# A change to a kernel

A Trainium2 kernel in raw Bass for eight cores. Each change is traced through the code before it is run; then its result is given, and at the end why.

## The inputs

From the reference program:

~~~python
D_MODEL = 1024
BATCH = 1
SEQ = 1024
DEPTH = 1
SSM_EXPAND = 2
SSM_D_INNER = SSM_EXPAND * D_MODEL
SSM_HEAD_DIM = 64
SSM_HEADS = SSM_D_INNER // SSM_HEAD_DIM
SSM_GROUPS = 8
SSM_STATE = 128
SSM_CONV = 4
SSM_CHUNK = 256
SSM_XBC = SSM_D_INNER + 2 * SSM_GROUPS * SSM_STATE
SC_WIDTH = D_MODEL
SC_CONV = 3
D_IN_PROJ = SSM_D_INNER + SSM_XBC + SSM_HEADS + 4 * SC_WIDTH
SPLIT_Z = SSM_D_INNER
SPLIT_XBC = SPLIT_Z + SSM_XBC
SPLIT_DT = SPLIT_XBC + SSM_HEADS
SPLIT_SCB = SPLIT_DT + SC_WIDTH
SPLIT_SCC = SPLIT_SCB + SC_WIDTH
SPLIT_SCX = SPLIT_SCC + SC_WIDTH
N_BRANCH = 2
DN_ALPHA = (2 * DEPTH) ** 0.25
DN_BETA = (8 * DEPTH) ** -0.25
LN_EPS = 1e-5
RMS_EPS = 1e-5
DT_MIN = 1e-3
DT_MAX = 1e-1
kernel_name = "hybrid_ssd_shortconv_gated_merge"
_drawn_inputs = setup_inputs
def setup_inputs(seed: int = 0) -> dict:
    key = jax.random.key(seed)
    ks = jax.random.split(key, 20)
    f32 = jnp.float32
    nrm = lambda k, shape, sc: jax.random.normal(k, shape, f32) * sc
    u_dt = jax.random.uniform(ks[7], (DEPTH, SSM_HEADS), f32)
    dt0 = jnp.exp(u_dt * (math.log(DT_MAX) - math.log(DT_MIN)) + math.log(DT_MIN))
    dt_bias = dt0 + jnp.log(-jnp.expm1(-dt0))
    return {
        "x": nrm(ks[0], (BATCH, SEQ, D_MODEL), 1.0),
        "c": nrm(ks[1], (BATCH, D_MODEL), 1.0),
        "w_mod": nrm(ks[2], (DEPTH, D_MODEL, 3 * D_MODEL), 0.5 * D_MODEL ** -0.5),
        "b_mod": nrm(ks[3], (DEPTH, 3 * D_MODEL), 0.01),
        "w_in": nrm(ks[4], (DEPTH, D_MODEL, D_IN_PROJ), D_MODEL ** -0.5),
        "conv_ssm_w": nrm(ks[5], (DEPTH, SSM_CONV, SSM_XBC), SSM_CONV ** -0.5),
        "conv_ssm_b": nrm(ks[6], (DEPTH, SSM_XBC), 0.01),
        "dt_bias": dt_bias,
        "a_log": jnp.log(jax.random.uniform(ks[8], (DEPTH, SSM_HEADS), f32, 1.0, 16.0)),
        "d_skip": 1.0 + nrm(ks[9], (DEPTH, SSM_HEADS), 0.1),
        "ssm_norm_w": 1.0 + nrm(ks[10], (DEPTH, SSM_D_INNER), 0.1),
        "conv_sc_w": nrm(ks[11], (DEPTH, SC_CONV, SC_WIDTH), SC_CONV ** -0.5),
        "w_branch_a": nrm(ks[12], (DEPTH, SSM_D_INNER, D_MODEL), DN_BETA * SSM_D_INNER ** -0.5),
        "w_branch_b": nrm(ks[13], (DEPTH, SC_WIDTH, D_MODEL), DN_BETA * SC_WIDTH ** -0.5),
        "w_gate": nrm(ks[14], (DEPTH, D_MODEL, N_BRANCH * D_MODEL), D_MODEL ** -0.5),
        "b_gate": nrm(ks[15], (DEPTH, N_BRANCH * D_MODEL), 0.01),
        "w_out": nrm(ks[16], (DEPTH, D_MODEL, D_MODEL), DN_BETA * D_MODEL ** -0.5),
        "ln_g": 1.0 + nrm(ks[17], (DEPTH, D_MODEL), 0.1),
        "ln_b": nrm(ks[18], (DEPTH, D_MODEL), 0.01),
    }
def setup_inputs(seed=0):
    import zlib
    import numpy as np
    out = dict(_drawn_inputs(seed))
    spreads = {}
    factors = {'b_mod': 8.0,
     'conv_ssm_b': 8.0,
     'd_skip': 8.0,
     'ssm_norm_w': 6.386,
     'b_gate': 30.065,
     'ln_b': 5.848}
    for name, (base, spread) in spreads.items():
        noise = np.random.default_rng([zlib.crc32(name.encode()), seed]).standard_normal(out[name].shape)
        drawn = base * np.exp(spread * noise) if base else spread * noise
        out[name] = __import__('jax').numpy.asarray(drawn.astype(out[name].dtype))
    for name, factor in factors.items():
        out[name] = (out[name] * factor).astype(out[name].dtype)
    return out
~~~

## The kernel

This version passes the check below. Parts that the changes do not touch are left out, as marked.

~~~python
import numpy as np
import concourse.bass as bass
from concourse import mybir
F32 = mybir.dt.float32
F32R = mybir.dt.float32r
ALU = mybir.AluOpType
ACT = mybir.ActivationFunctionType
N_CORES = 8
P = 128
SEQ = 1024
D = 1024
KT = D // P
CH = SEQ // P
OWN = SEQ - P
HALF = 512
QUARTER = 256
INNER = 2 * D
GROUPS = 8
GW = INNER // GROUPS
HEADS = 32
HPG = HEADS // GROUPS
HD = INNER // HEADS
HALO = 4
WIN = P + HALO
LN_EPS = 1e-5
RMS_EPS = 1e-5
ALPHA = 2.0 ** 0.25
X_COL = INNER
B_COL = X_COL + INNER
C_COL = B_COL + GROUPS * P
DT_COL = C_COL + GROUPS * P
SCB_COL = DT_COL + HEADS
SCC_COL = SCB_COL + D
SCX_COL = SCC_COL + D
SCG_COL = SCX_COL + D
CONV_W = 0
CONV_B = CONV_W + 4 * 32
SC_W = CONV_B + 32
B_MOD = SC_W + 3 * 8
NORM_W = B_MOD + 16
C_VEC = NORM_W + 16
MASK = C_VEC + 8
N_PAR = MASK + CH
R_DTB, R_ALOG, R_DSKIP, R_GATE = 0, HEADS, 2 * HEADS, 3 * HEADS
R_MOD = R_GATE + 2 * D
R_LNG = R_MOD + D
R_LNB = R_LNG + D
R_C = R_LNB + D
N_ROWS = R_C + D
RAW, RING = 3, 5
TAIL_RAW = 4
AHEAD = RING - 1
CV = 2
X_BY_SCALAR = 5
MOD_RING = 2
WIN_RING = 3
LO_PARTS = 2
LO_COLS = HALF // LO_PARTS
def schedule():
    own = {
        3: ([("C", 1)], [("SG", 0)]), 4: ([("SCC", 1)], [("SCX", 1)]), 5: ([], [("SB", 0)]),
        6: ([("C", 2)], [("SG", 1)]), 7: ([("SCC", 2), ("WA", 0)], [("WA", 1), ("SCX", 2)]), 8: ([], [("Z", 1)]),
        9: ([("C", 3)], [("SB", 1)]), 10: ([("SCC", 3), ("WA", 2)], [("WA", 3), ("SCX", 3)]), 11: ([], [("GT", 2)]),
        12: ([("C", 4)], []), 13: ([("SCC", 4), ("WA", 4)], [("WA", 5), ("SCX", 4)]), 14: ([], [("Z", 2)]),
        15: ([("C", 5)], []), 16: ([("SCC", 5), ("WA", 6)], [("WA", 7), ("SCX", 5)]), 17: ([], [("GT", 3)]),
        18: ([("C", 6)], [("SCC", 6)]), 19: ([("SCC", 7), ("WA", 8)], [("WA", 9), ("SCX", 6)]), 20: ([], [("Z", 3)]),
        21: ([("WA", 10), ("C", 7)], [("SCX", 7), ("WA", 11)]), 22: ([], [("GT", 1)]),
    }
    gate_mods = {5: (0,), 7: (1,), 8: (2,), 10: (3,), 11: (4,), 13: (5,), 14: (6,), 16: (7,), 17: (8,)}
    between = {16: [("qT", 0)], 19: [("gate", 0)], 22: [("qT", 1)]}
    jobs = [("first", 0), ("lo", ("P", 2, 0)), ("tap", 0), ("tap", 1),
            ("dt", 0), ("conv", 0), ("conv", 1), ("P", 2), ("dtT", 0), ("Q", 2), ("T", 0),
            ("tap", 2), ("C", 0), ("SCC", 0), ("decay", 0), ("hi", ("P", 3, 0)),
            ("conv", 2), ("Z", 0), ("T", 1), ("SCX", 0)]
    for i in range(3, 3 * GROUPS - 1):
        g, r = divmod(i, 3)
        jobs += [("P", i)] + (between.get(i, []) if r else [("A", g - 1)]) + [("Q", i), ("T", i - 1), ("tap", i)]
        jobs += own[i][0] + [("conv", i)] + own[i][1]
        jobs += [("mod", m) for m in gate_mods.get(i, ())] + [(("state", "y", "yT")[r], g - 1)]
        jobs += [("rms", g - 1)] if r == 2 else []
    i, g = 3 * GROUPS - 1, GROUPS - 1
    jobs += [("rms", g - 1), ("P", i), ("yT", g - 1), ("Q", i), ("tap", i), ("hi", ("WA", 2 * g - 1, 0)), ("conv", i),
             ("T", i - 1), ("WA", 2 * g - 2), ("GT", 0), ("T", i), ("WA", 2 * g - 1), ("A", g),
             ("state", g), ("WB", 0), ("y", g), ("WB", 1), ("yT", g), ("rms", g), ("WB", 2), ("WA", 2 * g), ("mix", 0),
             ("WB", 3), ("mT", 0), ("WA", 2 * g + 1), ("mix", 1), ("WO", 0), ("mT", 1), ("WO", 2), ("WO", 1), ("WO", 3)]
    return jobs
WINDOWS = ("C", "SCC", "SCX")
N_UNITS = {"first": 2, "P": 1, "Z": 4, "SG": 4, "SB": 4, "GT": 4,
           "WB": 2, "WA": 1, "WO": 2}
WHOLE = ("WB", "WO")
N_TFILLS = {"dt": 2, "dtT": 1, "decay": 1, "T": 2, "A": 1, "state": 1, "y": 1, "yT": 1, "qT": 1, "mT": 1, "gate": 2}
N_OFILLS = {"C": 1, "SCC": 1, "SCX": 1, "Z": 1, "SG": 1, "SB": 1, "GT": 1, "WB": 1, "WA": 1, "WO": 1}
def numbered():
    unit, tfill, ofill = {}, {}, {}
    n = t = o = 0
    for job in schedule():
        unit[job], tfill[job], ofill[job] = n, t, o
        n += N_UNITS.get(job[0], 0)
        t += N_TFILLS.get(job[0], 0)
        if job[0] in ("WB", "WO") and job[1] % 2:
            ofill[job] = ofill[(job[0], job[1] - 1)]
        else:
            o += N_OFILLS.get(job[0], 0)
    return unit, tfill, ofill, n
def tile_kind(i):
    return divmod(i, 3)
def conv_tile(i):
    g, r = tile_kind(i)
    return 16 + g if r == 0 else 2 * g + r - 1
def build(nc, x, par_in, rows_in, w_mod, w_mod_gate, w_dt, w_units, w_windows, out):
    jobs = schedule()
    unit, tfill, ofill, n_units = numbered()
    vector_units = [unit[(i[0], i[1])] + i[2] for kind, i in jobs if kind == "lo"]
    whole_units = [unit[job] + k for job in jobs if job[0] in WHOLE for k in range(N_UNITS[job[0]])]
    def lo_by_vector(n):
        return n in vector_units
    def slot_before(n):
        return max(m for m in range(n % RING, n, RING) if m not in whole_units)
    def split_count(n):
        return sum(m not in whole_units for m in range(n + 1))
    def lo_value(n):
        return sum(lo_by_vector(m) == lo_by_vector(n) and m not in whole_units for m in range(n + 1))
    top = [1152]
    def place(name, shape, dt=F32, at=None):
        size = (4 * int(np.prod(shape[1:])) + 31) // 32 * 32
        where = top[0] if at is None else at
        if at is None:
            top[0] += size
        return nc.alloc_sbuf_tensor_at(name, shape, dt, offset=where)
# ... lines 130 to 138 left out
    cv = place("cv", [P, CV, SEQ])
    bt_at = top[0]
    bt = place("bt", [P, CH - 1, P])
    xw_at = top[0]
    xw = place("xw", [P, CH, GW])
    xt_at = top[0]
    xt = place("xt", [P, CH, D])
    sz = place("sz", [P, INNER], at=xt_at)
    tg = place("tg", [P, 2 * D], at=xt_at + 8192)
    ya = place("ya", [P, D], at=xt_at + 16384)
    q = place("q", [P, D], at=xt_at + 20480)
    acc_g = place("acc_g", [P, D], at=xt_at + 24576)
    v_sc = place("v_sc", [P, KT, P], at=xt_at + 28672)
    h_f = place("h_f", [P, KT, P])
    b_scale1 = place("b_scale1", [P, KT], at=xw_at + 7488)
# ... lines 154 to 170 left out
    uf = place("uf", [P, 2, SEQ], at=cv_at)
# ... lines 172 to 177 left out
    tz = place("tz", [P, HALF])
    ident = place("ident", [P, P])
    tri = place("tri", [P, P])
    strict = place("strict", [P, P])
    strict_r = place("strict_r", [P, P], F32R)
    ones = place("ones", [P, P])
    par = place("par", [P, N_PAR])
    mhalf = place("mhalf", [P, CH])
    ms = place("ms", [P, CH])
    heads_row = place("heads_row", [P, 3 * HEADS])
    exp_a = place("exp_a", [P, HEADS], at=xw_at + 7168)
    dt_m = place("dt_m", [P, CH, HEADS])
    a_t = place("a_t", [P, CH, HEADS], at=small_at + 9 * 1024)
# ... lines 191 to 212 left out
    x_own = place("x_own", [P, D], at=u_at + 8192)
    lng_b = place("lng_b", [P, D], at=u_at + 20480)
    lnb_b = place("lnb_b", [P, D], at=u_at + 28672)
    pair = [nc.alloc_psum_tensor(f"pair{k}", [P, SEQ], F32) for k in range(2)]
    tbs = nc.alloc_psum_tensor("tbs", [P, SEQ], F32)
    tb = [tbs[:, HALF * k:HALF * (k + 1)] for k in range(2)]
    ows = nc.alloc_psum_tensor("ows", [P, SEQ], F32)
    ow = [ows[:, HALF * k:HALF * (k + 1)] for k in range(2)]
    last_columns = tb[tfill[("mT", 0)] % 2][:, 0:QUARTER]
    S = nc.alloc_semaphore
    consts = S("consts")
    par_in_s, heads_in, wdt_in = S("par_in"), S("heads_in"), S("wdt_in")
    x_in = [S(f"x_in{k}") for k in range(CH)]
    mod_in = [S(f"mod_in{k}") for k in range(MOD_RING)]
    raw_in = [S(f"raw_in{k}") for k in range(RAW + TAIL_RAW)]
    win_in, win_used = [S(f"win_in{k}") for k in range(WIN_RING)], S("windows_multiplied")
    uwin_s = S("u_window_copied")
    hi_done, lo_pool, lo_vec = S("hi_done"), S("lo_by_pool"), S("lo_by_vector")
    wdt_hi_s, wdt_lo_s = S("wdt_hi_done"), S("wdt_lo_done")
    used = S("units_multiplied")
    t_filled, t_free = S("t_filled"), [S("t_free0"), S("t_free1")]
    o_free = [S("o_free0"), S("o_free1")]
    ln_s, var_s, root_s, rstd_s = S("ln_steps"), S("variance_and_eps"), S("inverse_root"), S("rstd_ready")
    xn_act, xn_vec, xn_pool = S("x_normed_act"), S("x_normed_vec"), S("x_normed_pool")
    sc_in, c_in, c_bank_s = [[S(f"w_sc_in{k}_{a}") for a in range(2)] for k in range(KT)], S("c_row_in"), S("c_broadcast")
    mod_ready, gate_s, b1_s = S("mod_ready"), S("gate_steps"), S("scale_bias_plus_one")
    x_filled, uf_s, um_s, uhi_s = S("x_filled"), S("u_written"), S("u_masked"), S("u_hi")
    ulo_pool, ulo_vec = S("u_lo_by_pool"), S("u_lo_by_vector")
    tap_s, conv_s, silu_s = S("first_tap"), S("taps_added"), S("tile_ready")
    dt_sum_s, dts, dta, exp_a_s = S("dt_parts_added"), S("dt_steps"), S("dt_act_steps"), S("exp_a_ready")
    bo_s = S("b_own_copied")
    c_s, c_ready, v_s = S("c_taps"), S("c_ready"), S("v_steps")
    am_s = S("am_ready")
# ... lines 246 to 249 left out
    bg_in, x_own_in, late_in, last_s = S("gate_block_bias_in"), S("x_own_in"), S("late_in"), S("last_columns")
# ... lines 251 to 253 left out
    GT_ORDER = [i for kind, i in jobs if kind == "GT"]
# ... lines 255 to 257 left out
    def raw_slot(n):
        m = n - tail
        if m < 0:
            return n % RAW
        turn = m % (RAW + TAIL_RAW)
        return RAW + turn if turn < TAIL_RAW else (tail - RAW + turn - TAIL_RAW) % RAW
    def raw_loads(n):
        return sum(raw_slot(m) == raw_slot(n) for m in range(n + 1))
    def raw_unit(n):
        slot = raw_slot(n)
        if slot < RAW:
            return raw[:, slot, :].rearrange("p (j c) -> p j c", j=2)
        return raw_tail[:, 2 * (slot - RAW):2 * (slot - RAW) + 2, 0:HALF]
    def hi_unit(n):
        return w_hi[:, n % RING, :].rearrange("p (j c) -> p j c", j=2)
    def lo_unit(n):
        return w_lo[:, n % RING, :].rearrange("p (j c) -> p j c", j=2)
    def last_unit(job):
        return unit[job] + N_UNITS[job[0]] - 1
    def wait_used(eng, job):
        eng.wait_ge(used, last_unit(job) + 1)
    def wait_window(eng, job):
        eng.wait_ge(win_used, win_count(job) + 1)
    def wait_t(eng, t):
        eng.wait_ge(t_filled, t + 1)
    def wait_t_read(eng, t):
        eng.wait_ge(t_free[t % 2], t // 2 + 1)
    def wait_o_read(eng, o):
        eng.wait_ge(o_free[o % 2], o // 2 + 1)
    def wait_lo(eng, n):
        eng.wait_ge(lo_vec if lo_by_vector(n) else lo_pool, lo_value(n))
    def x_bank(kt):
        return pair[1] if kt == 1 else tbs
    def u_steps(kt, h):
        return 2 * kt + h + 1
    def wait_u_lo(eng, kt):
        eng.wait_ge(ulo_pool, min(kt + 1, KT - 1))
        eng.wait_ge(ulo_vec, kt + 1 if kt < KT - 1 else KT + 1)
    def bg_of(k):
        return bg_last if k == len(GT_ORDER) - 1 else bg_row
    def heads_of(row, g, n=HPG, h0=0):
        return row[:, HPG * g + h0:HPG * g + h0 + n]
    with nc.Block() as block:
        @block.sync
        def _(sp):
            def load_gate_mod(m):
                if m >= MOD_RING:
                    sp.wait_ge(gate_s, m - MOD_RING + 1)
                if m < KT:
                    sp.dma_start(wm[:, m % MOD_RING, :], w_mod_gate[m]).then_inc(mod_in[m % MOD_RING], 16)
                else:
                    sp.dma_start(wm[0:1, m % MOD_RING, :], rows_in[0:1, R_MOD:R_MOD + D]).then_inc(mod_in[m % MOD_RING], 16)
            def load_unit(n):
                if tail <= n < tail + TAIL_RAW:
                    wait_used(sp, ("P", 3 * GROUPS - 1))
                elif n >= RAW:
                    before = n - (RAW + TAIL_RAW if n >= tail else RAW)
                    if before in whole_units:
                        sp.wait_ge(used, before + 1)
                    else:
                        wait_lo(sp, before)
                sp.dma_start(raw_unit(n), w_units[n].rearrange("p (j c) -> p j c", j=2)).then_inc(raw_in[raw_slot(n)], 16)
            def load_x(first, end):
                for c in range(first, end):
                    sp.dma_start(xt[:, c, :], x[P * c:P * (c + 1), :]).then_inc(x_in[c], 16)
            def load_mod(kt):
                for a in range(2):
                    sp.dma_start(w_sc[:, a, kt, :], w_mod[kt, a]).then_inc(sc_in[kt][a], 16)
            load_x(0, 2)
            sp.dma_start(par[:], par_in).then_inc(par_in_s, 16)
            sp.dma_start(c_row[:], rows_in[0:1, R_C:R_C + D]).then_inc(c_in, 16)
            load_x(2, CH)
            load_unit(0)
            load_mod(0)
            load_unit(1)
            for kt in range(1, KT):
                load_mod(kt)
            sp.dma_start(wdt_raw[:], w_dt).then_inc(wdt_in, 16)
            sp.dma_start(heads_row[:], rows_in[0:1, 0:R_GATE].partition_broadcast(P).rearrange("p a d -> p (a d)")
                         ).then_inc(heads_in, 16)
            def load_window(job):
                k = win_count(job)
                if k >= WIN_RING:
                    sp.wait_ge(win_used, k - WIN_RING + 1)
                sp.dma_start(w_win[:, k % WIN_RING, :], w_windows[k]).then_inc(win_in[k % WIN_RING], 16)
            gt_loaded = [0]
            def load_gate_bias():
                k = gt_loaded[0]
                gt_loaded[0] += 1
                if k == len(GT_ORDER) - 1:
                    sp.wait_ge(gate_s, KT + 1)
                elif k:
                    wait_o_read(sp, ofill[("GT", GT_ORDER[k - 1])])
                sp.dma_start(bg_of(k)[:],
                             rows_in[0:1, R_GATE + HALF * GT_ORDER[k]:R_GATE + HALF * (GT_ORDER[k] + 1)]
                             .partition_broadcast(P).rearrange("p a d -> p (a d)")).then_inc(bg_in, 16)
# ... lines 354 to 362 left out
            for n in range(2, n_units):
                for m in mod_at.get(n, []):
                    load_gate_mod(m)
                if n in gt_at:
                    load_gate_bias()
                if n == unit[("WO", 1)]:
                    wait_o_read(sp, ofill[("GT", 0)])
                    sp.dma_start(x_own[:], x[OWN:SEQ, :]).then_inc(x_own_in, 16)
                for job in win_at.get(n, []):
                    load_window(job)
                load_unit(n)
            for dst, r0 in ((lng_b, R_LNG), (lnb_b, R_LNB)):
                sp.dma_start(dst[:], rows_in[0:1, r0:r0 + D].partition_broadcast(P).rearrange("p a d -> p (a d)")
                             ).then_inc(late_in, 16)
            for b in range(2):
                h = slice(HALF * b, HALF * (b + 1))
                sp.wait_ge(fin_s, 12 + b)
                sp.dma_start(out[:, h], ob[:, h]).then_inc(out_s, 16)
            sp.wait_ge(out_s, 32)
        @block.scalar
        def _(act):
            a_ = nc.scalar
            split = [0]
            def split_hi(upto):
                while split[0] <= min(upto, n_units - 1):
                    n = split[0]
                    split[0] += 1
                    if n in whole_units:
                        continue
                    act.wait_ge(raw_in[raw_slot(n)], 16 * raw_loads(n))
                    if n >= RING:
                        act.wait_ge(used, slot_before(n) + 1)
                    a_.copy(hi_unit(n), raw_unit(n)).then_inc(hi_done, 1)
            def normalise(c):
                act.wait_ge(rstd_s, c // (CH // 2) + 1)
                a_.activation(xt[:, c, :], xt[:, c, :], ACT.Identity, bias=shift_x[:, c:c + 1],
                              scale=rstd[:, c:c + 1]).then_inc(xn_act, 1)
            def u_fill(kt):
                act.wait_ge(x_filled, kt + 1)
                act.wait_ge(mod_ready, 2 * kt + 2)
                if kt >= 2:
                    wait_u_lo(act, kt - 2)
                    act.wait_ge(uwin_s, kt - 1)
                for h in range(2):
                    hs = slice(HALF * h, HALF * (h + 1))
                    a_.activation(uf[:, kt % 2, hs], x_bank(kt)[:, hs], ACT.Identity, bias=shift[:, kt:kt + 1],
                                  scale=scale1[:, kt:kt + 1]).then_inc(uf_s, 1)
                for h in range(2):
                    hs = slice(HALF * h, HALF * (h + 1))
                    act.wait_ge(um_s, u_steps(kt, h))
                    a_.copy(u2[:, 0, kt, hs], uf[:, kt % 2, hs]).then_inc(uhi_s, 1)
                a_.copy(u_win[:, kt, :], uf[:, kt % 2, SEQ - WIN:SEQ]).then_inc(uwin_s, 1)
            for c in range(CH // 2):
                normalise(c)
            split_hi(0)
            for c in range(CH // 2, X_BY_SCALAR):
                normalise(c)
            split_hi(1)
            for kt in range(KT):
                u_fill(kt)
                if kt == KT - 1:
                    split_hi(2)
                    act.wait_ge(wdt_in, 16)
                    a_.copy(wdt[:, :, 0:HEADS], wdt_raw[:]).then_inc(wdt_hi_s, 1)
            for job in jobs:
# ... lines 428 to 433 left out
                elif kind == "dt":
                    act.wait_ge(heads_in, 16)
                    a_.activation(exp_a[:], heads_row[:, R_ALOG:R_ALOG + HEADS], ACT.Exp).then_inc(exp_a_s, 1)
                    for k in range(2):
# ... lines 438 to 440 left out
                elif kind == "tap":
# ... lines 442 to 449 left out
                    a_.activation(cv[:, i % CV, :], pair[i % 2][:], ACT.Identity,
                                  bias=par[:, CONV_B + ct:CONV_B + ct + 1],
                                  scale=par[:, 4 * ct + 3:4 * ct + 4]).then_inc(tap_s, 1)
                    if i == 1:
                        split_hi(unit[job] + 2)
# ... lines 455 to 506 left out
                elif kind == "yT":
# ... lines 508 to 510 left out
                    for j in range(2):
                        a_.activation(y_hi[:, j, :], tb[t % 2][:, P * j:P * (j + 1)], ACT.Copy,
                                      scale=par[:, NORM_W + 2 * i + j:NORM_W + 2 * i + j + 1]).then_inc(yhi_s, 1)
                elif kind == "rms":
                    act.wait_ge(comb_s, 4 * (i + 1))
# ... lines 516 to 527 left out
        def _(pool):
            g_ = nc.gpsimd
            g_.memset(mhalf[:], -0.5).then_inc(consts, 1)
            g_.memset(ones[:], 1.0).then_inc(consts, 1)
            pool.wait_ge(consts, 2)
            g_.affine_select(out=ident[:], in_=ones[:], compare_op=ALU.is_equal, fill=0.0, base=0,
                             pattern=[[-1, P]], channel_multiplier=1).then_inc(consts, 1)
            g_.affine_select(out=tri[:], in_=ones[:], compare_op=ALU.is_ge, fill=0.0, base=0,
                             pattern=[[1, P]], channel_multiplier=-1).then_inc(consts, 1)
            g_.affine_select(out=strict[:], in_=ones[:], compare_op=ALU.is_gt, fill=0.0, base=0,
                             pattern=[[-1, P]], channel_multiplier=1).then_inc(consts, 1)
            pool.wait_ge(consts, 5)
            g_.tensor_copy(strict_r[:], strict[:]).then_inc(consts, 1)
            g_.memset(eps[:], LN_EPS).then_inc(consts, 1)
            def split_lo(n):
                pool.wait_ge(hi_done, split_count(n))
                for j in range(2):
                    for h in range(LO_PARTS):
                        cs = slice(LO_COLS * h, LO_COLS * (h + 1))
                        last = g_.tensor_tensor(lo_unit(n)[:, j, cs], raw_unit(n)[:, j, cs], hi_unit(n)[:, j, cs],
                                                ALU.subtract)
                last.then_inc(lo_pool, 1)
            roots = [0]
            def inverse_root(out, var, scale, eps, root, done):
                roots[0] += 1
                g_.tensor_scalar(ms[:, 0:root], var, scale, eps, ALU.mult, ALU.add).then_inc(var_s, 1)
                pool.wait_ge(var_s, roots[0])
                g_.tensor_tensor(out, ms[:, 0:root], mhalf[:, 0:root], ALU.pow).then_inc(done, 1)
            def x_rstd(half):
                cs = slice(CH // 2 * half, CH // 2 * (half + 1))
                pool.wait_ge(ln_s, 3 * CH // 2 * (half + 1))
                inverse_root(rstd[:, cs], mv[:, cs, 1], 1.0, LN_EPS, CH // 2, root_s)
            def y_root(g):
                pool.wait_ge(sq_s, g + 1)
                inverse_root(y_rstd[:, g:g + 1], sq[:, g:g + 1], 1.0 / GW, RMS_EPS, 1, y_rstd_s)
            pool.wait_ge(par_in_s, 16)
            x_rstd(0)
            x_rstd(1)
            pool.wait_ge(rstd_s, 2)
            g_.tensor_scalar(xt[:, CH - 1, :], xt[:, CH - 1, :], rstd[:, CH - 1:CH], shift_x[:, CH - 1:CH], ALU.mult, ALU.add
                             ).then_inc(xn_pool, 1)
            def u_mask(kt):
                for h in range(2):
                    ends = uf[:, kt % 2, HALF * h:HALF * (h + 1)].rearrange("p (c n) -> p c n", c=4)[:, :, P - HALO:P]
                    mask = par[:, MASK + 4 * h:MASK + 4 * h + 4].unsqueeze(2).broadcast_to([P, 4, HALO])
                    pool.wait_ge(uf_s, u_steps(kt, h))
                    g_.tensor_tensor(ends, ends, mask, ALU.mult).then_inc(um_s, 1)
            def u_lo(kt):
                pool.wait_ge(uhi_s, u_steps(kt, 0))
                for part in range(LO_PARTS):
                    cs = slice(LO_COLS * part, LO_COLS * (part + 1))
                    last = g_.tensor_tensor(u2[:, 1, kt, cs], uf[:, kt % 2, cs], u2[:, 0, kt, cs], ALU.subtract)
                last.then_inc(ulo_pool, 1)
            split_lo(0)
            u_mask(0)
            split_lo(1)
            for kt in range(1, KT):
                u_mask(kt)
                u_lo(kt - 1)
            pool.wait_ge(wdt_hi_s, 1)
            g_.tensor_tensor(wdt[:, :, HEADS:2 * HEADS], wdt_raw[:], wdt[:, :, 0:HEADS], ALU.subtract).then_inc(wdt_lo_s, 1)
            am_at = {unit[("P", min(3 * g + 3, 3 * GROUPS - 1))]: g for g in range(GROUPS)}
            root_at = {unit[("WA", 2 * g)]: g for g in range(GROUPS - 2)}
            root_at[last_unit(("GT", 0))] = GROUPS - 2
            root_at[last_unit(("WB", 3))] = GROUPS - 1
            for n in range(2, n_units):
# ... lines 594 to 597 left out
                if n in am_at:
                    g = am_at[n]
                    pool.wait_ge(dts, 13)
                    wait_t(pool, tfill[("decay", 0)])
                    if g:
                        wait_t(pool, tfill[("A", g - 1)])
                    for am, a_own in ((am_hi, a_hi), (am_lo, a_lo)):
                        g_.tensor_tensor(am[:], tri[:].unsqueeze(1).broadcast_to([P, HPG, P]),
# ... lines 606 to 608 left out
        def _(dve):
            v = nc.vector
            def x_rstd(half):
                cs = slice(CH // 2 * half, CH // 2 * (half + 1))
                dve.wait_ge(root_s, half + 1)
                v.scalar_tensor_tensor(out=shift_x[:, cs], in0=mv[:, cs, 0], scalar=-1.0, in1=rstd[:, cs],
                                       op0=ALU.mult, op1=ALU.mult).then_inc(rstd_s, 1)
            def x_stats(c):
                dve.wait_ge(x_in[c], 16)
                if c >= 2:
                    dve.wait_ge(ln_s, 3 * (c - 1))
                for k in range(2):
                    v.bn_stats(stats[:, c % 2, k, :], xt[:, c, HALF * k:HALF * (k + 1)]).then_inc(ln_s, 1)
                dve.wait_ge(ln_s, 3 * c + 2)
                v.bn_aggr(mv[:, c, :], stats[:, c % 2, :, :].rearrange("p a b -> p (a b)")).then_inc(ln_s, 1)
            def add_mod(kt):
                if kt == 0:
                    dve.wait_ge(c_bank_s, 1)
                    dve.wait_ge(b1_s, 1)
                for a, start, total in ((0, par[:, B_MOD + kt:B_MOD + kt + 1], shift), (1, b_scale1[:, kt:kt + 1], scale1)):
                    dve.wait_ge(sc_in[kt][a], 16)
                    v.tensor_tensor_reduce(out=w_sc[:, a, kt, :], in0=w_sc[:, a, kt, :], in1=ows[:], scale=1.0, scalar=start,
                                           op0=ALU.mult, op1=ALU.add, accum_out=total[:, kt:kt + 1]).then_inc(mod_ready, 1)
            def add_gate_mod(m):
                dve.wait_ge(mod_in[m % MOD_RING], 16 * (m // MOD_RING + 1))
                rows = wm[:, m % MOD_RING, :]
                if m:
                    dve.wait_ge(gate_s, m)
                if m == 0:
                    v.tensor_scalar(acc_g[:], rows, par[:, C_VEC:C_VEC + 1], None, ALU.mult).then_inc(gate_s, 1)
                elif m < KT:
                    v.scalar_tensor_tensor(out=acc_g[:], in0=rows, scalar=par[:, C_VEC + m:C_VEC + m + 1], in1=acc_g[:],
                                           op0=ALU.mult, op1=ALU.add).then_inc(gate_s, 1)
                else:
                    v.tensor_tensor(acc_g[0:1, :], acc_g[0:1, :], rows[0:1, :], ALU.add).then_inc(gate_s, 1)
            def split_lo(n):
                dve.wait_ge(hi_done, split_count(n))
                v.tensor_tensor(lo_unit(n), raw_unit(n), hi_unit(n), ALU.subtract).then_inc(lo_vec, 1)
            for c in range(CH // 2 + 1):
                x_stats(c)
            x_rstd(0)
            dve.wait_ge(par_in_s, 16)
            v.tensor_scalar(b_scale1[:], par[:, B_MOD + KT:B_MOD + 2 * KT], 1.0, None, ALU.add).then_inc(b1_s, 1)
            for c in range(CH // 2 + 1, CH):
                x_stats(c)
            x_rstd(1)
            dve.wait_ge(rstd_s, 2)
            for c in range(X_BY_SCALAR, CH - 1):
                v.tensor_scalar(xt[:, c, :], xt[:, c, :], rstd[:, c:c + 1], shift_x[:, c:c + 1], ALU.mult, ALU.add
                                ).then_inc(xn_vec, 1)
            def u_lo(kt, h):
                hs = slice(HALF * h, HALF * (h + 1))
                dve.wait_ge(uhi_s, u_steps(kt, h))
                v.tensor_tensor(u2[:, 1, kt, hs], uf[:, kt % 2, hs], u2[:, 0, kt, hs], ALU.subtract).then_inc(ulo_vec, 1)
            add_mod(0)
            for kt in range(1, KT):
                add_mod(kt)
                u_lo(kt - 1, 1)
            for h in range(2):
                u_lo(KT - 1, h)
            def dt_steps(t):
                step = [0]
                def done(ins):
                    step[0] += 1
                    ins.then_inc(dts, 1)
                bias = heads_row[:, 0:HEADS].unsqueeze(1).broadcast_to([P, CH, HEADS])
                parts = tb[t % 2][:].rearrange("p (c a h) -> p c a h", c=CH, a=2)
                wait_t(dve, t)
                dve.wait_ge(heads_in, 16)
                v.tensor_tensor(dtv[0][:], parts[:, :, 0, :], bias, ALU.add).then_inc(dt_sum_s, 1)
                dve.wait_ge(dt_sum_s, 1)
                v.tensor_tensor(dtv[0][:], parts[:, :, 1, :], dtv[0][:], ALU.add).then_inc(t_free[t % 2], 1)
                wait_t_read(dve, t)
                done(v.scalar_tensor_tensor(out=dtv[1][:], in0=dtv[0][:], scalar=-1.0, in1=dtv[0][:],
# ... lines 683 to 710 left out
            for job in jobs:
                kind, i = job
                t, o = tfill[job], ofill[job]
                if kind == "conv":
                    tile, c4 = cv[:, i % CV, :], 4 * conv_tile(i)
                    dve.wait_ge(tap_s, i + 1)
                    for k in range(1, 4):
                        if k > 1:
                            dve.wait_ge(conv_s, 3 * i + k - 1)
                        v.scalar_tensor_tensor(out=tile[:, k:SEQ], in0=pair[i % 2][:, 0:SEQ - k],
                                               scalar=par[:, c4 + 3 - k:c4 + 4 - k], in1=tile[:, k:SEQ],
                                               op0=ALU.mult, op1=ALU.add).then_inc(conv_s, 1)
                elif kind == "mod":
                    add_gate_mod(i)
# ... lines 725 to 908 left out
        def _(pe):
            mm = nc.tensor.matmul
            tr = nc.tensor.transpose
            def three(bank, s_hi, s_lo, m_hi, m_lo, start, stop):
                mm(bank, s_hi, m_hi, start=start, stop=False)
                mm(bank, s_hi, m_lo, start=False, stop=False)
                return mm(bank, s_lo, m_hi, start=False, stop=stop)
            def tile_part(n, i, h, ks):
                s, hs = n % RING, slice(HALF * h, HALF * (h + 1))
                for k in ks:
                    f = slice(P * k, P * (k + 1))
                    last = three(pair[i % 2][:, hs], w_hi[:, s, f], w_lo[:, s, f], u2[:, 0, k, hs], u2[:, 1, k, hs],
                                 k == 0, k == KT - 1)
                return last
            def unit_block(bank, n, j, hi, lo):
                wait_lo(pe, n)
                for k in (2 * j, 2 * j + 1):
                    s, cs = n % RING, slice(HALF * (k % 2), HALF * (k % 2 + 1))
                    last = three(bank[:], hi[:, k, :], lo[:, k, :], w_hi[:, s, cs], w_lo[:, s, cs], k == 0, k == KT - 1)
                last.then_inc(used, 1)
            def whole_block(bank, n, j, rows):
                pe.wait_ge(raw_in[raw_slot(n)], 16 * raw_loads(n))
                for k in (2 * j, 2 * j + 1):
                    last = mm(bank[:], rows[:, k, :], raw_unit(n)[:, k % 2, :], start=k == 0, stop=k == KT - 1)
                last.then_inc(used, 1)
            def t_bank(t):
                if t >= 2:
                    wait_t_read(pe, t - 2)
                return tb[t % 2]
            def o_bank(o):
                if o >= 2:
                    wait_o_read(pe, o - 2)
                return ow[o % 2]
            def x_transposes(kt):
                for c in range(CH):
                    if kt >= 2 and c % 4 == 0:
                        pe.wait_ge(uf_s, u_steps(kt - 1 if kt > 2 else 0, c // 4))
                    if kt == 0 and c % 4 == 0:
                        pe.wait_ge(xn_act, X_BY_SCALAR if c else CH // 2)
                    if kt == 0 and X_BY_SCALAR <= c < CH - 1:
                        pe.wait_ge(xn_vec, c - X_BY_SCALAR + 1)
                    if kt == 0 and c == CH - 1:
                        pe.wait_ge(xn_pool, 1)
                    last = tr(x_bank(kt)[:, P * c:P * (c + 1)], xt[:, c, P * kt:P * (kt + 1)], ident[:])
                last.then_inc(x_filled, 1)
            def first_hi(n, k, lo_of_weights):
                f = slice(P * k, P * (k + 1))
                w = (w_lo if lo_of_weights else w_hi)[:, n % RING, f]
                for h in range(2):
                    hs = slice(HALF * h, HALF * (h + 1))
                    pe.wait_ge(uhi_s, u_steps(k, h))
                    mm(pair[n][:, hs], w, u2[:, 0, k, hs], start=k == 0 and not lo_of_weights, stop=False)
            def first_lo(n, k):
                f = slice(P * k, P * (k + 1))
                for h in range(2):
                    hs = slice(HALF * h, HALF * (h + 1))
                    last = mm(pair[n][:, hs], w_hi[:, n % RING, f], u2[:, 1, k, hs], start=False, stop=k == KT - 1)
                if k == KT - 1:
                    last.then_inc(used, 1)
# ... lines 968 to 973 left out
            x_transposes(1)
            for k in range(KT):
                if 2 <= k < KT - 1:
                    x_transposes(k + 1)
                for n in range(2):
                    if k == 0 and n == 1:
                        x_transposes(2)
                        pe.wait_ge(uf_s, u_steps(1, 1))
                    pe.wait_ge(hi_done, n + 1)
                    first_hi(n, k, False)
                    if k == 0:
                        wait_lo(pe, n)
                    first_hi(n, k, True)
                if k:
                    wait_u_lo(pe, k - 1)
                    for n in range(2):
                        first_lo(n, k - 1)
            wait_u_lo(pe, KT - 1)
# ... lines 992 to 1009 left out
                    tile_part(unit[("P", i)], i, 1, range(KT)).then_inc(used, 1)
# ... lines 1011 to 1051 left out
                    def columns(cs, n0, ks, dst=None):
                        for k in ks:
                            last = mm(bank[:, cs] if dst is None else dst, m_f[:, k, :], raw_unit(n0 + (k % 4) // 2)[:, k % 2, cs], start=k == 0,
                                      stop=k == KT - 1)
                        return last
# ... lines 1057 to 1132 left out
    def stationary(w):
        return [w.reshape(KT, P, P).transpose(1, 0, 2).reshape(P, KT * P)]
    def moving(w):
        return [w[2 * P * j:2 * P * (j + 1)].reshape(2, P, HALF).transpose(1, 0, 2).reshape(P, 2 * HALF)
                for j in range(w.shape[0] // (2 * P))]
    def prefix(i):
        g, r = tile_kind(i)
        c0 = B_COL + P * g if r == 0 else X_COL + GW * g + P * (r - 1)
        return stationary(w_in[:, c0:c0 + P])
# ... lines 1142 to 1163 left out
def kernel(**inputs):
# ... lines 1165 to 1171 left out
    b_mod, w_mod = a["b_mod"][0], a["w_mod"][0]
# ... lines 1173 to 1175 left out
    rows = np.concatenate([a["dt_bias"][0], a["a_log"][0], a["d_skip"][0], a["b_gate"][0], b_mod[2 * D:],
                           a["ln_g"][0], a["ln_b"][0], a["c"][0]])[None]
    w_in = a["w_in"][0]
    w_dt = w_in[:, DT_COL:DT_COL + HEADS].reshape(KT, P, HEADS).transpose(1, 0, 2)
    units, windows = lay_out_units(w_in, a["w_gate"][0], a["w_branch_a"][0], a["w_branch_b"][0], a["w_out"][0])
    shared = {"rows": rows, "w_mod": w_sc, "w_mod_gate": w_mod[:, 2 * D:].reshape(KT, P, D), "w_dt": w_dt, "w_units": units,
              "w_windows": windows}
    in_maps = []
    for core in range(N_CORES):
        blank = P * (N_CORES - 1 - core)
        mask = np.zeros((P, CH), np.float32)
        mask[:, blank // P:] = 1.0
        par = np.concatenate([conv_w, columns(a["conv_ssm_b"][0]), sc_w, *b_sc,
                              columns(a["ssm_norm_w"][0]), columns(a["c"][0]), mask], 1)
        x_core = np.concatenate([np.zeros((blank, D), np.float32), x[0:SEQ - blank]], 0)
        in_maps.append({name: np.ascontiguousarray(value) for name, value in (shared | {"x": x_core, "par": par}).items()})
    nc = bacc.Bacc("TRN2", target_bir_lowering=False, num_devices=N_CORES, dynamic_dma_scratch_size=1024)
    given = {name: nc.dram_tensor(name, value.shape, F32, kind="ExternalInput").ap() for name, value in in_maps[0].items()}
    out = nc.dram_tensor("out", (P, D), F32, kind="ExternalOutput").ap()
    build(nc, given["x"], given["par"], given["rows"], given["w_mod"], given["w_mod_gate"], given["w_dt"], given["w_units"],
          given["w_windows"], out)
    r = run_bass_kernel_spmd(nc, in_maps, core_ids=list(range(N_CORES)))
    return np.concatenate([r.results[core]["out"] for core in range(N_CORES)], 0)[None]
~~~

## The check

Each version is built for the chip and then run in the instruction-level simulator with its race detector on. The run must end, and the outputs must be finite and agree with the reference within bounds. A version can fail by a data race, a semaphore race, a deadlock, NaN or inf, wrong values, a read of memory that it has not written, or a refusal by the build. The simulator fills memory that was never written with NaN and refuses most reads of bytes that still belong to an earlier tile.

## Change 1, to the kernel above

~~~diff
--- before.py
+++ after.py
@@ -51,7 +51,7 @@
 TAIL_RAW = 4
 AHEAD = RING - 1
 CV = 2
-X_BY_SCALAR = 5
+X_BY_SCALAR = 6
 MOD_RING = 2
 WIN_RING = 3
 LO_PARTS = 2
@@ -107,7 +107,7 @@
 def conv_tile(i):
     g, r = tile_kind(i)
     return 16 + g if r == 0 else 2 * g + r - 1
-def build(nc, x, par_in, rows_in, w_mod, w_mod_gate, w_dt, w_units, w_windows, out):
+def build(nc, x, x_par, rows_in, w_mod, w_mod_gate, w_dt, w_units, w_windows, out):
     jobs = schedule()
     unit, tfill, ofill, n_units = numbered()
     vector_units = [unit[(i[0], i[1])] + i[2] for kind, i in jobs if kind == "lo"]
@@ -143,6 +143,8 @@
     xw = place("xw", [P, CH, GW])
     xt_at = top[0]
     xt = place("xt", [P, CH, D])
+    par = place("par", [P, N_PAR])
+    xt_par = place("xt_par", [P, D + N_PAR], at=xt_at + 4 * (CH - 1) * D)
     sz = place("sz", [P, INNER], at=xt_at)
     tg = place("tg", [P, 2 * D], at=xt_at + 8192)
     ya = place("ya", [P, D], at=xt_at + 16384)
@@ -181,7 +183,6 @@
     strict = place("strict", [P, P])
     strict_r = place("strict_r", [P, P], F32R)
     ones = place("ones", [P, P])
-    par = place("par", [P, N_PAR])
     mhalf = place("mhalf", [P, CH])
     ms = place("ms", [P, CH])
     heads_row = place("heads_row", [P, 3 * HEADS])
@@ -221,7 +222,7 @@
     last_columns = tb[tfill[("mT", 0)] % 2][:, 0:QUARTER]
     S = nc.alloc_semaphore
     consts = S("consts")
-    par_in_s, heads_in, wdt_in = S("par_in"), S("heads_in"), S("wdt_in")
+    heads_in, wdt_in = S("heads_in"), S("wdt_in")
     x_in = [S(f"x_in{k}") for k in range(CH)]
     mod_in = [S(f"mod_in{k}") for k in range(MOD_RING)]
     raw_in = [S(f"raw_in{k}") for k in range(RAW + TAIL_RAW)]
@@ -236,7 +237,8 @@
     xn_act, xn_vec, xn_pool = S("x_normed_act"), S("x_normed_vec"), S("x_normed_pool")
     sc_in, c_in, c_bank_s = [[S(f"w_sc_in{k}_{a}") for a in range(2)] for k in range(KT)], S("c_row_in"), S("c_broadcast")
     mod_ready, gate_s, b1_s = S("mod_ready"), S("gate_steps"), S("scale_bias_plus_one")
-    x_filled, uf_s, um_s, uhi_s = S("x_filled"), S("u_written"), S("u_masked"), S("u_hi")
+    x_filled, uf_s, uhi_s = S("x_filled"), S("u_written"), S("u_hi")
+    um_vec, um_pool = S("u_masked_by_vector"), S("u_masked_by_pool")
     ulo_pool, ulo_vec = S("u_lo_by_pool"), S("u_lo_by_vector")
     tap_s, conv_s, silu_s = S("first_tap"), S("taps_added"), S("tile_ready")
     dt_sum_s, dts, dta, exp_a_s = S("dt_parts_added"), S("dt_steps"), S("dt_act_steps"), S("exp_a_ready")
@@ -320,13 +322,15 @@
             def load_x(first, end):
                 for c in range(first, end):
                     sp.dma_start(xt[:, c, :], x[P * c:P * (c + 1), :]).then_inc(x_in[c], 16)
+            def load_x_and_par():
+                sp.dma_start(xt_par[:], x_par).then_inc(x_in[CH - 1], 16)
             def load_mod(kt):
                 for a in range(2):
                     sp.dma_start(w_sc[:, a, kt, :], w_mod[kt, a]).then_inc(sc_in[kt][a], 16)
-            load_x(0, 2)
-            sp.dma_start(par[:], par_in).then_inc(par_in_s, 16)
+            load_x(0, CH // 2)
             sp.dma_start(c_row[:], rows_in[0:1, R_C:R_C + D]).then_inc(c_in, 16)
-            load_x(2, CH)
+            load_x(CH // 2, CH - 1)
+            load_x_and_par()
             load_unit(0)
             load_mod(0)
             load_unit(1)
@@ -367,7 +371,7 @@
                     load_gate_bias()
                 if n == unit[("WO", 1)]:
                     wait_o_read(sp, ofill[("GT", 0)])
-                    sp.dma_start(x_own[:], x[OWN:SEQ, :]).then_inc(x_own_in, 16)
+                    sp.dma_start(x_own[:], x_par[:, 0:D]).then_inc(x_own_in, 16)
                 for job in win_at.get(n, []):
                     load_window(job)
                 load_unit(n)
@@ -409,7 +413,10 @@
                                   scale=scale1[:, kt:kt + 1]).then_inc(uf_s, 1)
                 for h in range(2):
                     hs = slice(HALF * h, HALF * (h + 1))
-                    act.wait_ge(um_s, u_steps(kt, h))
+                    if kt == 0:
+                        act.wait_ge(um_vec, h + 1)
+                    else:
+                        act.wait_ge(um_pool, u_steps(kt - 1, h))
                     a_.copy(u2[:, 0, kt, hs], uf[:, kt % 2, hs]).then_inc(uhi_s, 1)
                 a_.copy(u_win[:, kt, :], uf[:, kt % 2, SEQ - WIN:SEQ]).then_inc(uwin_s, 1)
             for c in range(CH // 2):
@@ -560,7 +567,6 @@
             def y_root(g):
                 pool.wait_ge(sq_s, g + 1)
                 inverse_root(y_rstd[:, g:g + 1], sq[:, g:g + 1], 1.0 / GW, RMS_EPS, 1, y_rstd_s)
-            pool.wait_ge(par_in_s, 16)
             x_rstd(0)
             x_rstd(1)
             pool.wait_ge(rstd_s, 2)
@@ -571,7 +577,7 @@
                     ends = uf[:, kt % 2, HALF * h:HALF * (h + 1)].rearrange("p (c n) -> p c n", c=4)[:, :, P - HALO:P]
                     mask = par[:, MASK + 4 * h:MASK + 4 * h + 4].unsqueeze(2).broadcast_to([P, 4, HALO])
                     pool.wait_ge(uf_s, u_steps(kt, h))
-                    g_.tensor_tensor(ends, ends, mask, ALU.mult).then_inc(um_s, 1)
+                    g_.tensor_tensor(ends, ends, mask, ALU.mult).then_inc(um_pool, 1)
             def u_lo(kt):
                 pool.wait_ge(uhi_s, u_steps(kt, 0))
                 for part in range(LO_PARTS):
@@ -579,7 +585,6 @@
                     last = g_.tensor_tensor(u2[:, 1, kt, cs], uf[:, kt % 2, cs], u2[:, 0, kt, cs], ALU.subtract)
                 last.then_inc(ulo_pool, 1)
             split_lo(0)
-            u_mask(0)
             split_lo(1)
             for kt in range(1, KT):
                 u_mask(kt)
@@ -647,10 +652,9 @@
             for c in range(CH // 2 + 1):
                 x_stats(c)
             x_rstd(0)
-            dve.wait_ge(par_in_s, 16)
-            v.tensor_scalar(b_scale1[:], par[:, B_MOD + KT:B_MOD + 2 * KT], 1.0, None, ALU.add).then_inc(b1_s, 1)
             for c in range(CH // 2 + 1, CH):
                 x_stats(c)
+            v.tensor_scalar(b_scale1[:], par[:, B_MOD + KT:B_MOD + 2 * KT], 1.0, None, ALU.add).then_inc(b1_s, 1)
             x_rstd(1)
             dve.wait_ge(rstd_s, 2)
             for c in range(X_BY_SCALAR, CH - 1):
@@ -660,7 +664,14 @@
                 hs = slice(HALF * h, HALF * (h + 1))
                 dve.wait_ge(uhi_s, u_steps(kt, h))
                 v.tensor_tensor(u2[:, 1, kt, hs], uf[:, kt % 2, hs], u2[:, 0, kt, hs], ALU.subtract).then_inc(ulo_vec, 1)
+            def first_mask(h):
+                ends = uf[:, 0, HALF * h:HALF * (h + 1)].rearrange("p (c n) -> p c n", c=4)[:, :, P - HALO:P]
+                mask = par[:, MASK + 4 * h:MASK + 4 * h + 4].unsqueeze(2).broadcast_to([P, 4, HALO])
+                dve.wait_ge(uf_s, u_steps(0, h))
+                v.tensor_tensor(ends, ends, mask, ALU.mult).then_inc(um_vec, 1)
             add_mod(0)
+            for h in range(2):
+                first_mask(h)
             for kt in range(1, KT):
                 add_mod(kt)
                 u_lo(kt - 1, 1)
@@ -977,11 +988,12 @@
                     x_transposes(k + 1)
                 for n in range(2):
                     if k == 0 and n == 1:
-                        x_transposes(2)
                         pe.wait_ge(uf_s, u_steps(1, 1))
                     pe.wait_ge(hi_done, n + 1)
                     first_hi(n, k, False)
                     if k == 0:
+                        if n == 0:
+                            x_transposes(2)
                         wait_lo(pe, n)
                     first_hi(n, k, True)
                 if k:
@@ -1188,11 +1200,12 @@
         par = np.concatenate([conv_w, columns(a["conv_ssm_b"][0]), sc_w, *b_sc,
                               columns(a["ssm_norm_w"][0]), columns(a["c"][0]), mask], 1)
         x_core = np.concatenate([np.zeros((blank, D), np.float32), x[0:SEQ - blank]], 0)
-        in_maps.append({name: np.ascontiguousarray(value) for name, value in (shared | {"x": x_core, "par": par}).items()})
+        own = {"x": x_core[0:OWN], "x_par": np.concatenate([x_core[OWN:SEQ], par], 1)}
+        in_maps.append({name: np.ascontiguousarray(value) for name, value in (shared | own).items()})
     nc = bacc.Bacc("TRN2", target_bir_lowering=False, num_devices=N_CORES, dynamic_dma_scratch_size=1024)
     given = {name: nc.dram_tensor(name, value.shape, F32, kind="ExternalInput").ap() for name, value in in_maps[0].items()}
     out = nc.dram_tensor("out", (P, D), F32, kind="ExternalOutput").ap()
-    build(nc, given["x"], given["par"], given["rows"], given["w_mod"], given["w_mod_gate"], given["w_dt"], given["w_units"],
+    build(nc, given["x"], given["x_par"], given["rows"], given["w_mod"], given["w_mod_gate"], given["w_dt"], given["w_units"],
           given["w_windows"], out)
     r = run_bass_kernel_spmd(nc, in_maps, core_ids=list(range(N_CORES)))
     return np.concatenate([r.results[core]["out"] for core in range(N_CORES)], 0)[None]
~~~

### Trace

1. The hunks, in order.
- `X_BY_SCALAR` goes from 5 to 6: normalised chunks of `xt`, `xn_act`, `xn_vec`.
- `build` takes `x_par` in place of `par_in`.
- `par` moves to directly behind `xt`; `xt_par` [P, D + N_PAR] is laid over `xt` chunk 7 and `par`.
- `par_in_s` goes; `um_s` becomes `um_vec` and `um_pool`.
- Sync queue: chunk 7 and `par` arrive in one DMA on `x_in[7]`, loads are reordered, and `x_own` comes from `x_par`.
- Scalar: waits for the mask on two semaphores.
- Pool: loses its `par_in_s` wait and `u_mask(0)`.
- Vector: `b_scale1` moves behind the last `x_stats`; `first_mask` is new.
- Tensor: `x_transposes(2)` moves into the n = 0 trip.
- Host: `x` has 896 rows; `x_par` is [128, 1024 + 232].

2. Does `X_BY_SCALAR = 6` leave a chunk undone or done twice? Scalar runs `normalise` for 0..3, then `range(4, 6)` gives 4 and 5, so `xn_act` reaches 6. Vector runs `range(6, 7)`, chunk 6 only, so `xn_vec` reaches 1. Pool does chunk 7. Tensor at kt = 0 waits for `xn_act` 4 at c = 0, `xn_act` 6 at c = 4, `xn_vec` 6 - 6 + 1 = 1 at c = 6, and `xn_pool` 1 at c = 7. Chunk 5 needs `xn_act` 6, already waited for at c = 4. Chunks 4 and 5 wait for `rstd_s` 2, which comes from both `x_rstd` calls. Every chunk has one writer and one wait.

3. Do the bytes of `xt_par` match `xt[:, 7]` followed by `par`? `xt` is 8 * 1024 * 4 = 32768 bytes, a multiple of 32, so `par` starts at `xt_at + 32768`. `xt_par` starts at `xt_at + 4 * 7 * 1024 = xt_at + 28672`, and column 1024 falls at +32768, the first byte of `par`. N_PAR: CONV_B 128, SC_W 160, B_MOD 184, NORM_W 200, C_VEC 216, MASK 224, end 232. That is 928 bytes, already a multiple of 32. `xt_par` ends at 28672 + 5024 = 33696 = 32768 + 928, where `h_f` begins. No byte of `h_f` is touched.

4. Do aliases over `xt` now run into `par`, which lives to the end? `sz` covers 0..8192, `tg` 8192..16384, `ya` to 20480, `q` to 24576, `acc_g` to 28672, and `v_sc` 28672..32768. `v_sc` stops exactly at `par`. The placements of lines 154 to 170 are left out, so an alias reaching beyond `xt` there cannot be read. The total is unchanged, because the same 928 bytes moved.

5. Who reads `par` before it lands? The writer is `sp.dma_start(xt_par[:], x_par).then_inc(x_in[CH - 1], 16)`. The count of 16 is the full completion, and by the Trainium skill's DMA page only the full 16 means that all data has landed. `load_x(CH // 2, CH - 1)` covers chunks 4..6, so `x_in[7]` has a single DMA. On Vector, `x_stats(7)` waits for `x_in[7]` 16, and `b_scale1` now stands after it; `add_mod` and `first_mask` come later still. On Pool, `x_rstd(1)` waits for `ln_s` 3 * 4 * 2 = 24, and the 24th increment is the `bn_aggr` of chunk 7, after that wait. `u_mask(1)` is later. Scalar reads `par` first at "tap", after `u_fill(0)` waited for `mod_ready` 2, which Vector posts after `x_stats(7)`. The removed wait is covered on each printed reader.

6. Is `b_scale1` still ready? Its only printed reader, `add_mod`, waits for `b1_s` 1 at kt = 0. `b_scale1` spans `xw_at + 7488` to 7520; `exp_a` ends at 7296. Unaffected.

7. Mask counts. Vector's `first_mask(0)` waits for `uf_s` 1 and gives `um_vec` 1; h = 1 waits for 2 and gives 2. Scalar at kt = 0 waits for `um_vec` h + 1. Pool starts at kt = 1: waits for `uf_s` 3, gives `um_pool` 1; Scalar waits for `u_steps(0, 0)` = 1. Middle, kt = 4, h = 1: Pool's eighth increment against `u_steps(3, 1)` = 8. Last, kt = 7, h = 1: increment 14 against `u_steps(6, 1)` = 14. All equal.

8. Races on `uf[:, 0]`: Pool's `u_lo(0)` reads half 0 after `uhi_s` 1, whose copy waited for `um_vec` 1. Vector's `u_lo(0, 1)` waits for `uhi_s` 2, posted behind `um_vec` 2. `u_win` is copied on Scalar after both waits. Refill at kt = 2 waits for `ulo_pool` 1, `ulo_vec` 1 and `uwin_s` 1, all behind the masks. Vector's operands are [P, 4, 4] views in SBUF and a broadcast view of `par`, both starting at partition 0, so the quadrant hazard has no hold.

9. Can Vector's new wait close a cycle? `first_mask` needs `uf_s` 2, which needs `x_filled` 1 and `mod_ready` 2. The second is posted by `add_mod(0)` just before. The first needs step 2's chunks, normalised earlier, and no second `add_mod`. Vector then runs `add_mod(1)`, giving `mod_ready` 4 for `u_fill(1)`. Pool's `split_lo(0)` and `split_lo(1)` need `hi_done` 1 and 2, both posted before `u_fill(0)`. Pool then waits for `uf_s` 3, with `x_filled` 2 coming from `x_transposes(1)` into `pair[1]` before the loop. No cycle.

10. `x_transposes(2)` now sits after `first_hi(0, 0, False)`. It writes `tbs`, last read by `u_fill(0)`, and waits for `uf_s` `u_steps(0, c // 4)` = 1 and 2 before each half. Does it disturb the open group in `pair[0]`? The Trainium skill's PSUM page limits the clearing of written bits to the output's own bank, and `tbs` is other banks. The n = 1 trip keeps `uf_s` 4 before writing `pair[1]`. `x_transposes(3)` at k = 2 waits for `uf_s` 5 and 6, and its own `u_fill(2)` needs `x_filled` 3, now posted earlier. `u_fill(2)` also needs the lows of kt = 0, which need nothing from Tensor later than `x_transposes(1)`.

11. Sources: `x_core[OWN:SEQ]` is 128 rows and `par` 128 rows, so the concatenation is [128, 1256], matching `xt_par`. `x_own` reads `x_par[:, 0:D]`, the same values as rows 896..1023. Chunks 0..6 use rows up to 896, the new extent of `x`. Both names come into `given` through `shared | own`, and the call passes `given["x_par"]`. Lines left out could name `um_s`, `par_in_s` or `par_in`; no printed line still does.

12. Weighing: no printed line gives a fault. The riskiest new access is the read of `par` without its own semaphore, closed by `dve.wait_ge(x_in[c], 16)` at c = 7 and Pool's `ln_s` 24. Next is Vector's in-place mask, closed by `act.wait_ge(um_vec, h + 1)`. What remains is an unseen alias or name. The forecast is a pass.

Verdict before the run: it passes the check (chance of passing: 91 in 100).

### Result

The version read memory that it had not written, or went out of bounds.

~~~text
RuntimeError: Attempt to read data for sbuf tensor xt_59 (id: 16) accessed memory that's potentially conflicting with
  - xt_par_61 (line 129, 
~~~

## Trying a fix

The message, cut after "line 129, ", says that a read made through `xt` (xt_59) met bytes that belong to `xt_par` (xt_par_61). `load_x_and_par` is the DMA that fills chunk 7, and its destination is `xt_par`, a separate allocation at `xt_at + 28672`. `x_stats(7)` then reads those bytes as `xt[:, c, ...]`. Its wait on `x_in[7]` is in order: the name is the fault. The added `xt_par = place(...)` line set it off. `par` has the same slip, since its 928 bytes at `xt_at + 32768` are also written only through `xt_par`. A repair that keeps the single DMA must let writer and readers share one tensor. One allocation of 8192 + 232 columns, with `xt`, `par` and `xt_par` as views, mends every reader at once and moves no address.

~~~diff
--- before.py
+++ after.py
@@ -143,7 +143,8 @@
     xw = place("xw", [P, CH, GW])
     xt_at = top[0]
-    xt = place("xt", [P, CH, D])
-    par = place("par", [P, N_PAR])
-    xt_par = place("xt_par", [P, D + N_PAR], at=xt_at + 4 * (CH - 1) * D)
+    xt_all = place("xt_all", [P, CH * D + N_PAR])
+    xt = xt_all[:, 0:CH * D].rearrange("p (c d) -> p c d", c=CH)
+    par = xt_all[:, CH * D:CH * D + N_PAR]
+    xt_par = xt_all[:, (CH - 1) * D:CH * D + N_PAR]
     sz = place("sz", [P, INNER], at=xt_at)
     tg = place("tg", [P, 2 * D], at=xt_at + 8192)
~~~

The DMA, the statistics and every `par` reader now use `xt_all`, so the refused read goes. The allocation takes 4 * 8424 = 33696 bytes, the same total, and `h_f` stays put. The new risk is that `sz`, `tg`, `acc_g` and `v_sc` overlay part of the tensor while `par` is still read; this holds if ownership goes by bytes. A left-out line might also need a handle where a view now stands. Both seem unlikely, and the waits were already sound. Chance of passing: 86 in 100.

The patched version passed the check.

The run confirms that one tensor with views satisfies the check. It did not test `xt` and `par` separately, and the patched version was not run on a chip. Addresses, the single DMA, waits and order are the same as before, so the patch states the sharing and quiets the check without changing the program's work. It gives up no overlap and no part of the change. No other printed place needs the same mend.

## Why change 1 failed

The rule comes from the message and the check's stated terms: the simulator tracks which tensor's data bytes hold, and refuses most reads of them through another overlapping tensor. Before the change, `load_x(2, CH)` filled chunk 7 as `xt` and a DMA of its own filled `par[:]`, so each was read through the tensor that had been written.

On a chip only the checker objects. By the Trainium skill's SBUF page an operand is a start address with steps and counts, so no name reaches the hardware. The DMA page makes the full 16 mean landed data, and step 5's waits stand on it. No chip run shows this.

The trace in hindsight. Step 5 left the gap, though its waits are right. It quoted `sp.dma_start(xt_par[:], x_par).then_inc(x_in[CH - 1], 16)` as the writer and closed with "The removed wait is covered on each printed reader". It checked when the bytes land, but not under which tensor they are written. Step 3 had already shown two further tensors under the same bytes and tested only the arithmetic. Step 12 carried the gap on by treating the read of `par` as a question of semaphores. Its statement that "no printed line gives a fault" was false, and the forecast of a pass fell with it. Its "What remains is an unseen alias or name" was false too, since the alias at fault is in a printed line.

The printed code showed it: `xt`, `par` and `xt_par` are three calls of `place`, each making its own `nc.alloc_sbuf_tensor_at`. The aliases `sz`, `tg` and `v_sc` are a different case: they likely replace old data, whereas `xt_par` was meant to hand data over.

The counts in steps 2, 7 and 10 hold on recount.

To carry over. When a change loads bytes through a new tensor placed over existing ones, check for every first read that the same tensor, or a view of it, was the one written. Matching addresses and a full semaphore wait do not satisfy this simulator.
